# A change to a kernel

A Trainium2 kernel in raw Bass. Each change is traced through the code before it is run; then its result is given, and at the end why.

## The inputs

From the reference program:

~~~python
D_MODEL = 2048
BATCH = 1
SEQ = 512
DEPTH = 2
D_MIX = D_MODEL
N_GROUPS = 4
GROUP_W = D_MIX // N_GROUPS
ROPE_THETA = 500000.0
NORM_EPS = 1e-6
Q_BLOCK = 128
RW_HEAD = 64
RW_HEADS = GROUP_W // RW_HEAD
RW_DECAY_LORA = 32
RW_A_LORA = 32
RW_V_LORA = 32
RW_GN_EPS = 64e-5
RW_COLS = 3 * GROUP_W + RW_DECAY_LORA + RW_A_LORA
ML_HEADS = 4
ML_HEAD = GROUP_W // ML_HEADS
ML_CONV = 4
ML_CHUNK = 64
ML_COLS = 4 * GROUP_W + 2 * ML_HEADS
MLA_HEADS = 4
MLA_V = GROUP_W // MLA_HEADS
MLA_NOPE = 128
MLA_ROPE = 64
MLA_QK = MLA_NOPE + MLA_ROPE
MLA_Q_LORA = 384
MLA_KV_LORA = 256
MLA_COLS = MLA_Q_LORA + MLA_KV_LORA + MLA_ROPE
DA_HEADS = 4
DA_V = GROUP_W // DA_HEADS
DA_QK = DA_V // 2
DA_ROT = DA_QK // 4
DA_COLS = 3 * GROUP_W
IN_WIDTHS = (D_MIX, RW_COLS, ML_COLS, MLA_COLS, DA_COLS)
N_IN = sum(IN_WIDTHS)
kernel_name = 'hybrid_rwkv7_mlstm_mla_diffattn_parallel_heads'
~~~

The reference program's inputs, by name, type and shape:

~~~text
x: float32 [1, 512, 2048]
norm_g: float32 [2, 2048]
w_in: float32 [2, 2048, 7944]
w_out: float32 [2, 2048, 2048]
branch_beta: float32 [2, 4]
rw_mu: float32 [2, 1600]
rw_w0: float32 [2, 512]
rw_w_up: float32 [2, 32, 512]
rw_a0: float32 [2, 512]
rw_a_up: float32 [2, 32, 512]
rw_v0: float32 [1, 512]
rw_v_dn: float32 [1, 512, 32]
rw_v_up: float32 [1, 32, 512]
rw_k_k: float32 [2, 512]
rw_k_a: float32 [2, 512]
rw_r_k: float32 [2, 8, 64]
rw_ln_w: float32 [2, 512]
rw_ln_b: float32 [2, 512]
ml_conv_w: float32 [2, 4, 1024]
ml_conv_b: float32 [2, 1024]
ml_i_b: float32 [2, 4]
ml_f_b: float32 [2, 4]
ml_norm_g: float32 [2, 512]
mla_q_norm_g: float32 [2, 384]
mla_kv_norm_g: float32 [2, 256]
mla_w_q_b: float32 [2, 384, 768]
mla_w_kv_b: float32 [2, 256, 1024]
mla_q_g: float32 [2, 192]
mla_k_g: float32 [2, 192]
da_q_g: float32 [2, 64]
da_k_g: float32 [2, 64]
da_lq1: float32 [2, 64]
da_lk1: float32 [2, 64]
da_lq2: float32 [2, 64]
da_lk2: float32 [2, 64]
da_sub_g: float32 [2, 128]
~~~

## The kernel

This version passes the check below. Parts that the changes do not touch are left out, as marked.

~~~python
from contextlib import ExitStack
import math
import numpy as np
import concourse.bass as bass
from concourse import mybir
BF16 = mybir.dt.bfloat16
F32 = mybir.dt.float32
F32R = mybir.dt.float32r
ALU = mybir.AluOpType
ACT = mybir.ActivationFunctionType
AX = mybir.AxisListType.X
P = 128
D, T, DEPTH = 2048, 512, 2
NT = T // P
KT = D // P
G = 512
EPS = 1e-6
GN_EPS = 64e-5
HEADS = 4
RW_CHUNK = 64
NCH = T // RW_CHUNK
LEVELS = (2, 4, 8, 16, 32)
MASKED = -1e30
Z0 = 0
RW0 = D
RW_COLS = 3 * G + 64
# ... lines 27 to 29 left out
N_IN = DA0 + 3 * G
LANE = 32
PIECES = (
# ... lines 33 to 44 left out
NG = len(PIECES)
TOKEN_MAJOR = (G_MLV, G_DAV)
KV1, KPE_LORA, GATES = (4 * G_MISC + j for j in range(3))
STEPS = NG * KT
EARLY_K = 12
OUT_PARTS = ((0, EARLY_K), (EARLY_K, KT))
OUT = [(4 * q + c, c, k, k == k0, k == k1 - 1) for q, (k0, k1) in enumerate(OUT_PARTS) for c in range(4) for k in range(k0, k1)]
TAIL = 4 * (len(OUT_PARTS) - 1)
TAIL_K = KT - EARLY_K
EARLY = sum(q < TAIL for q, *_ in OUT)
ALL_STEPS = STEPS + len(OUT)
HI_FIRST, HI_LAST = 2 * KT, STEPS + EARLY + 4
N_RAW, N_SPLIT = 6, 4
SPLIT_AHEAD = STEPS + EARLY + 2
LOADED_AHEAD = SPLIT_AHEAD + N_RAW
Y_LOADS = STEPS - KT + 3 + N_RAW + N_SPLIT
def tiles_of(g):
    return 3 if g == G_MISC else 4
ROWS_OF_MEAN = (slice(0, 3), slice(3, 4))
PROJ_TILES = [(n, m) for n in range(STEPS) for m in range(tiles_of(n // KT))]
OUT_TILES = [(n, m) for n in range(STEPS, STEPS + EARLY) for m in range(4)]
FILL = dict(
    begin=4, la_first=36, la_sums=18, la_v=4, la_heads=(7, 7, 7, 7), la_qk=(17, 11, 13, 11),
    la_probs=(13, 13, 13, 13), la_turned=(3, 3, 3, 3), la_gate=(4, 4, 4, 4),
    rw_first=8, rw_lora=(10, 10, 10, 9), rw_factors=(31, 33, 33, 33), rw_turned=(3, 3, 3, 3), rw_v=(2, 2, 2, 2),
    rw_gram=(4, 4, 4, 4), rw_x=(2, 2, 2, 2), rw_level=(1, 1, 1, 1), rw_step=(1, 1, 1, 1), rw_levels=(1, 1, 1, 1),
    rw_pu=(2, 2, 2, 2), rw_local=(4, 4, 4, 4), rw_outer=(1, 1, 1, 1), rw_state=(1, 1, 1, 1), rw_state_last=(0, 0, 0, 0),
    rw_carried=(3, 3, 3, 3), rw_gate=(13, 14, 13, 12),
    ml_first=25, ml_qk=(19, 10, 10, 10), ml_s=(8, 7, 7, 6), ml_h=(14, 14, 13, 11), ml_gate=(7, 12, 12, 12),
    da_first=21, da_sums=(14, 10, 10, 10), da_scores=(6, 6, 6, 6), da_half=(12, 17, 15, 16), da_turned=(3, 3, 3, 3),
    da_osq=(3, 4, 3, 3), da_gate=(9, 10, 10, 10))
COLS, _at = {}, 0
for _name, _n in (("rw_mu", 13), ("rw_w0", 4), ("rw_a0", 4), ("rw_v0", 4), ("rw_k_k", 4), ("rw_k_a", 4),
                  ("rw_r_k", 4), ("rw_ln_w", 4), ("rw_ln_b", 4), ("ml_conv_w", 32), ("ml_conv_b", 8),
                  ("ml_norm_g", 4), ("mla_q_norm_g", 3), ("mla_kv_norm_g", 2), ("mla_q_g", 2),
                  ("mla_k_g", 2), ("da_q_g", 1), ("da_k_g", 1), ("da_q_g_swapped", 1), ("da_k_g_swapped", 1), ("da_sub_g", 1), ("norm_g", 16),
                  ("gate_bias", 1), ("lambdas", 4)):
    COLS[_name] = _at
    _at += _n
N_PAR = _at
CONST = {}
_at = 0
for _name, _n in (("ident", P), ("ones", P), ("bones", P), ("eps", 2),
                  ("mask_b", P), ("mask_k", P), ("levels", 5 * 64), ("level1", 64), ("reset", T),
                  ("eye64", 64), ("centre", P),
                  ("neg", P), ("rot_mla", 64), ("cos_mla", T), ("sin_mla", T),
                  ("cos_da", T), ("sin_da", T),
                  ("causal", P), ("sel_u", 4 * P), ("sel_f", 4 * P), ("sel_u4", 4)):
    CONST[_name] = (_at, _n)
    _at += _n
N_CONST = _at
ALWAYS = CONST["mask_b"][0]
RW_CONST = (ALWAYS, CONST["neg"][0])
LA_CONST = (CONST["rot_mla"][0], CONST["cos_da"][0])
DA_CONST = (CONST["cos_da"][0], CONST["causal"][0])
ML_CONST = (CONST["causal"][0], N_CONST)
SWAPPED = np.concatenate([np.arange(8, 16), np.arange(0, 8), np.arange(16, 64)])
def constants():
    c = np.zeros((P, N_CONST), np.float32)
    def put(name, a):
        c[:a.shape[0], CONST[name][0]:CONST[name][0] + a.shape[1]] = a
    r, q = np.arange(P)[:, None], np.arange(P)[None, :]
    put("ident", np.eye(P))
    put("ones", np.ones((P, P)))
    same = r // 64 == q // 64
    put("bones", same * 1.0)
    put("eps", np.tile(np.array([[EPS, GN_EPS]]), (P, 1)))
    s, t = r % 64, np.arange(64)[None, :]
    strict, incl = s < t, s <= t
    put("mask_b", np.concatenate([strict * 1.0, incl * -1.0], 1))
    put("mask_k", np.concatenate([strict * 1.0, incl * 1.0], 1))
    put("levels", np.concatenate([
        (s // (2 * b) == t // (2 * b)) & (s // b % 2 == 1) & (t // b % 2 == 0) for b in LEVELS], 1) * 1.0)
    put("level1", ((t == s + 1) & (s % 2 == 0)) * 1.0)
    put("reset", np.tile((np.arange(T) % RW_CHUNK != 0) * 1.0, (P, 1)))
    put("eye64", (r % 64 == np.arange(64)[None, :]) * 1.0)
    put("centre", np.eye(P) - same / 64.0)
    put("neg", (q > r) * MASKED)
    theta = np.float32(500000.0)
    def tables(rot):
        inv = theta ** (-np.arange(0, rot, 2, dtype=np.float32) / np.float32(rot))
        ang = np.arange(T, dtype=np.float32)[:, None] * inv[None, :]
        return np.cos(ang).T.astype(np.float32), np.sin(ang).T.astype(np.float32)
    cs, sn = tables(64)
    put("cos_mla", np.concatenate([cs, cs, cs, cs]))
    put("sin_mla", np.concatenate([sn, sn, sn, sn]))
    def rotation(n, half, block):
        m = np.zeros((n, n), np.float32)
        for b in range(0, n, block):
            for j in range(half):
                m[b + half + j, b + j] = -1.0
                m[b + j, b + half + j] = 1.0
        return m
    put("rot_mla", np.concatenate([rotation(64, 32, 64)] * 2))
    cs, sn = tables(16)
    cd, sd = np.ones((P, T), np.float32), np.zeros((P, T), np.float32)
# ... lines 141 to 154 left out
def parameters(given):
    table = np.zeros((P, DEPTH, N_PAR + 4), np.float32)
    def put(name, layer, values, at=0):
        first = COLS[name]
        table[at:at + values.shape[1], layer, first:first + values.shape[0]] = values.T
# ... lines 160 to 180 left out
def planned():
    left, plan = PROJ_TILES + OUT_TILES, {}
    def place(name, h=0, j=0, through=None):
        if through is None:
            n = FILL[name][h] if isinstance(FILL[name], tuple) else FILL[name]
        else:
            n = sum(step < (through + 1) * KT for step, _ in left)
        plan[name, h, j] = left[:n]
        del left[:n]
        assert name[:3] == "da_" or all(step < STEPS for step, _ in plan[name, h, j]), name
# ... lines 191 to 243 left out
PLAN = planned()
def tiles_before(g):
    return 4 * g - (g > G_MISC)
def out_end(q):
    return STEPS + sum(r <= q for r, *_ in OUT)
def z_tile(tile):
    return 4 * (G_Z_RW, G_Z_ML, G_Z_LA, G_Z_DA)[tile // 4] + tile % 4
def build(nc, a, out):
    with ExitStack() as ctx:
        def sb(name, shape, dt=F32):
            return ctx.enter_context(nc.sbuf_tensor(name, shape, dt))
        def sem(name):
            return ctx.enter_context(nc.semaphore(name))
# ... lines 257 to 269 left out
        ARENA = 24528
        arena = sb("arena", [P, ARENA])
        def carve(at, *shape):
            n = int(np.prod(shape))
            assert at + n <= ARENA, (at, n)
            v = arena[:, at:at + n]
            if len(shape) == 2:
                v = v.rearrange("p (a b) -> p a b", a=shape[0])
            if len(shape) == 3:
                v = v.rearrange("p (a b c) -> p a b c", a=shape[0], b=shape[1])
            return v
        class Region:
            def __init__(self, at=0):
                self.at = at
            def __call__(self, *shape):
                v = carve(self.at, *shape)
                self.at += int(np.prod(shape))
                return v
        def const(name, region=None, first=0):
            at, n = CONST[name]
            return (always if region is None else region)[:, at - first:at - first + n]
        ps_proj = ctx.enter_context(nc.psum_tensor("ps_proj", [P, 4, 512], F32))
        ps = ctx.enter_context(nc.psum_tensor("ps", [P, 4, 512], F32))
        p_dram = nc.dram_tensor("projected", (4 * NG, P, T), F32, kind="Internal").ap()
        y_hi_dram = nc.dram_tensor("gated_hi", (EARLY_K, P, T), F32, kind="Internal").ap()
        y_lo_dram = nc.dram_tensor("gated_lo", (EARLY_K, P, T), F32, kind="Internal").ap()
        x_dram = out[0].rearrange("(i p) d -> p i d", p=P)
        ident, ones, bones = const("ident"), const("ones"), const("bones")
        eps_col, gn_eps_col = const("eps")[:, 0:1], const("eps")[:, 1:2]
        x_tok = carve(ARENA - NT * D, NT, D)
        def col(name, j=0):
            return par[:, COLS[name] + j:COLS[name] + j + 1]
# ... lines 302 to 317 left out
        rg = Region()
        rw_const = rg(RW_CONST[1] - RW_CONST[0])
        rw_lora = rg(T + 1)
        rw_in = rg(2, T + 1)
        rw_v = rg(4, T + 1)
# ... lines 323 to 327 left out
        rw_ar = rg(NT, 2, P)
        rw_beta, rw_kappa = rg(T), rg(T)
        rw_bn_at = rg.at
        rw_bn, rw_kt = rg(T), rg(T)
        rw_bonus = rg(T)
        rw_abv = rg(NT, 2, P)
        rw_bnT, rw_ktT, rw_vT = rg(NT, P), rg(NT, P), rg(NT, P)
        rw_gb, rw_gk = rg(8, P), rg(8, P)
        rw_wup, rw_vup = rg(G), rg(G)
        rw_vdn = rg(4, 32)
        rw_z, rw_yo = rg(T), rg(T)
        rw_wl = rg(NCH)
        ml_early = rg.at
        r2 = Region(reused)
        rw_xt, rw_x, rw_y, rw_pu = r2(8, 64), r2(8, 64), r2(8, 64), r2(8, P)
        assert r2.at <= reused + 3 * T + 5 * T
        rw_gt = rw_beta.rearrange("p (c k) -> p c k", c=NCH)
        rw_wli = rw_kappa.rearrange("p (c k) -> p c k", c=NCH)
        rw_st = carve(rw_bn_at, NCH + 1, 64)
        rw_yl, rw_e, rw_vd = rw_kf, rw_w, rw_d
        y_parts = ps[:, 2:4, 256:512].rearrange("p c (i t) -> p c i t", i=NT)
        mask_b = const("mask_b", rw_const, RW_CONST[0])
        mask_k = const("mask_k", rw_const, RW_CONST[0])
        levels = const("levels", rw_const, RW_CONST[0])
        level1 = const("level1", rw_const, RW_CONST[0])
        reset = const("reset", rw_const, RW_CONST[0])
        eye64 = const("eye64", rw_const, RW_CONST[0])
        centre = const("centre", rw_const, RW_CONST[0])
        rg = Region()
        la_const = rg(LA_CONST[1] - LA_CONST[0])
        la_in = rg(5, T)
        la_pe = rg(T)
        la_p_at = rg.at
        la_sq = rg(5, T)
        la_p = carve(la_p_at, NT, T)
        la_wq, la_wq_pe = rg(3, G), rg(3, 256)
        la_wkv = rg(2, 1024)
        la_rs_at = rg.at
        la_rs = rg(2, T)
        la_rsk, la_rq = carve(la_rs_at, T), carve(la_rs_at + T, NT)
# ... lines 368 to 379 left out
        rg = Region()
# ... lines 381 to 399 left out
        rg = Region()
# ... lines 401 to 467 left out
        s_rw_factors = sem("rw_factors")
        s_rw_turned = sem("rw_turned")
        s_rw_turned_copied = sem("rw_turned_copied")
        s_rw_bonus_ready = sem("rw_bonus_ready")
        s_rw_v_turned = sem("rw_v_turned")
        s_rw_v_copied = sem("rw_v_copied")
# ... lines 474 to 559 left out
        def steps_of_weights():
            for g, pieces in enumerate(PIECES):
                for k in range(KT):
                    yield "w_in", k, pieces
            for _, c, k, *_ in OUT:
                yield "w_out", k, [(c * G, G)]
# ... lines 566 to 571 left out
        for layer in range(DEPTH + 1):
# ... lines 573 to 580 left out
            with nc.Block() as block:
# ... lines 582 to 608 left out
                def _(pool):
                    for at_all in range(tail_base + SPLIT_AHEAD if tail else 0, split_to):
# ... lines 611 to 617 left out
                        if HI_FIRST <= n < HI_LAST:
                            nc.gpsimd.tensor_scalar(hi, src, 1.0, None, ALU.mult).then_inc(s_hi_split, 1)
                            pool.wait_ge(s_hi_split, of * (HI_LAST - HI_FIRST) + n - HI_FIRST + 1)
                        else:
# ... lines 622 to 629 left out
                def _(pe):
# ... lines 631 to 660 left out
                    def out_product(n, i, bank):
                        _, _, k, first, last_k = OUT[n - STEPS]
                        w1, w2 = w_hi[:, n % N_SPLIT, :], w_lo[:, n % N_SPLIT, :]
                        y1, y2 = h_hi[:, k, i * P:(i + 1) * P], h_lo[:, k, i * P:(i + 1) * P]
                        for j, (lhsT, rhs) in enumerate(((y1, w1), (y1, w2), (y2, w1))):
                            last = mm(bank[:, i, :], lhsT, rhs, start=(first and j == 0),
                                      stop=(last_k and j == 2))
                        if i == 3:
                            last.then_inc(s_split_used, 1)
                        elif last_k:
                            last.then_inc(s_out_done, 1)
                    def out_early(n, i):
                        q, c, k, first, _ = OUT[n - STEPS]
                        if i == 0:
                            pe.wait_ge(s_raw_split, base + n + 1)
                            if c == 0:
                                pe.wait_ge(s_y_loaded[k // 3], 32)
                        if first:
                            if q:
                                pe.wait_ge(s_out_added, tail * 16 + 4 * (q - 1) + i + 1)
                            elif i == 0:
                                pe.wait_ge(s_proj_copied, tiles_before(NG))
                        out_product(n, i, ps_proj)
                    def fill(name, h=0, j=0):
                        for n, m in PLAN[name, h, j]:
                            (project if n < STEPS else out_early)(n, m)
# ... lines 687 to 748 left out
                    def turn_probs(n, probs, pt, v, h, name):
                        for j in range(NT):
                            for i in range(j, NT):
                                last = turn(ps[:, j, i * P:(i + 1) * P], probs[:, i, j * P:(j + 1) * P], ident)
                        last.then_inc(s_probs_turned, 1)
                        fill(name, h)
                        pe.wait_ge(s_probs_t_copied, NT * (n + 1))
                        for j in range(NT):
                            last = mm(ps[:, 0, j * P:T], v[:, j, h * P:(h + 1) * P], pt[:, j, j * P:T],
                                      start=(j == 0), stop=(j == NT - 1))
                        last.then_inc(s_pv_done, 1)
# ... lines 760 to 814 left out
                    for hp in range(4):
# ... lines 816 to 818 left out
                        mm(ps[:, 0, :], rw_wup[0:32, cols], rw_lora[0:32, 1:T + 1], start=True, stop=True)
                        last = mm(ps[:, 1, :], rw_wup[32:64, cols], rw_lora[32:64, 1:T + 1], start=True, stop=True)
                        if mixes_v:
                            last = mm(ps[:, 2, :], rw_vup[64:96, cols], rw_vd[64:96, :], start=True, stop=True)
                        last.then_inc(s_rw_lora_mm, 1)
                        fill("rw_lora", hp)
                        pe.wait_ge(s_rw_kk_sq, hp + 1)
                        mm(ps[:, 3, :], bones, rw_sq, start=True, stop=True).then_inc(s_rw_kk_sum, 1)
                        fill("rw_factors", hp)
                        pe.wait_ge(s_rw_factors, hp + 1)
                        for i in range(NT):
                            turn(ps[:, 0, i * P:(i + 1) * P], rw_ar[:, i, 0, :], ident)
                            turn(ps[:, 1, i * P:(i + 1) * P], rw_bn[:, i * P:(i + 1) * P], ident)
                            turn(ps[:, 2, i * P:(i + 1) * P], rw_kt[:, i * P:(i + 1) * P], ident)
                        mm(ps[:, 3, :], bones, rw_sq, start=True, stop=True).then_inc(s_rw_turned, 1)
                        fill("rw_turned", hp)
                        pe.wait_ge(s_rw_turned_copied, 3 * hp + 1)
                        for i in range(NT):
                            last = mm(ps[:, 0, i * P:(i + 1) * P], rw_v[:, hp, 1 + i * P:1 + (i + 1) * P], centre,
                                      start=True, stop=True)
                        last.then_inc(s_rw_v_turned, 1)
                        fill("rw_v", hp)
                        pe.wait_ge(s_rw_v_copied, hp + 1)
                        halves = (slice(0, 64), slice(64, P))
                        for f, factor in enumerate((rw_beta, rw_kappa)):
                            if f:
                                pe.wait_ge(s_rw_bonus_ready, hp + 1)
                            for i in range(NT):
                                for c, chunk in enumerate(halves):
                                    for h, half in enumerate(halves):
                                        last = mm(ps[chunk, 2 * f + h, i * P:(i + 1) * P],
                                                  factor[half, i * P + 64 * c:i * P + 64 * c + 64],
                                                  rw_ar[half, i, :, chunk], start=True, stop=True)
                            last.then_inc(s_rw_gram, 1)
                        fill("rw_gram", hp)
                        pe.wait_ge(s_rw_xt_first, hp + 1)
                        swapped = ((halves[0], halves[1]), (halves[1], halves[0]))
                        for i in range(NT):
                            for q in halves:
                                mm(ps[q, 0, i * 64:(i + 1) * 64], rw_xt[q, i, :], ident[q, q], start=True, stop=True)
                        for i in range(NT):
                            for q in halves:
# ... lines 861 to 1056 left out
                def _(act):
                    counts = [0]
                    def link(ins):
                        counts[0] += 1
                        ins.then_inc(s_act_order, 1)
                        act.wait_ge(s_act_order, counts[0])
                    def evacuate(g, m):
# ... lines 1064 to 1067 left out
                        if g == G_DAV:
                            nc.scalar.activation(da_v[:, m, :], ps_proj[:, m, :], ACT.Copy).then_inc(s_proj_copied, 1)
                            return
                        if g:
                            act.wait_ge(s_stored[m], 16 * (g - (m == 3 and g > G_MISC)))
                        rows = 2 * LANE if g == G_MISC and m == 2 else P
                        nc.scalar.activation(stage[0:rows, m, :], ps_proj[0:rows, m, :], ACT.Copy).then_inc(s_proj_copied, 1)
                        act.wait_ge(s_proj_copied, tiles_before(g) + m + 1)
                        act.dma_start(p_dram[4 * g + m, 0:rows], stage[0:rows, m, :]).then_inc(s_stored[m], 16)
                    def high_part(at_all):
                        act.wait_ge(s_raw_loaded[at_all % N_RAW], raw_target[at_all])
                        if at_all >= N_SPLIT:
                            act.wait_ge(s_split_used, at_all - N_SPLIT + 1)
                        width = widths[at_all]
                        nc.scalar.activation(w_hi[:, at_all % N_SPLIT, 0:width], raw[:, at_all % N_RAW, 0:width], ACT.Copy
                                             ).then_inc(s_hi_by_act, 1)
                    def fill(name, h=0, j=0):
                        for n, m in PLAN[name, h, j]:
                            if n < STEPS and n % KT == KT - 1:
                                evacuate(n // KT, m)
                            if m == tiles_of(n // KT if n < STEPS else 0) - 1 and n + N_SPLIT < HI_FIRST:
                                high_part(base + n + N_SPLIT)
                    def wait_stored(g):
                        for m in range(4):
                            act.wait_ge(s_stored[m], 16 * (g + 1 - (m == 3 and g >= G_MISC)))
                    def load_z(tile, z):
                        act.dma_start(z, p_dram[z_tile(tile)]).then_inc(s_z_loaded, 16)
                    def tanh_z(n, z, e):
                        act.wait_ge(s_z_loaded, 16 * (n + 1))
                        if n % 4 and n < EARLY_K:
                            act.wait_ge(s_y_kept, 32 * n)
                        nc.scalar.activation(e, z, ACT.Tanh, scale=0.5).then_inc(s_z_tanh, 1)
                    def keep_y(n, tile, yo, z, e):
                        act.wait_ge(s_y_ready, n + 1)
                        if n % 4 < 3:
                            load_z(tile + 1, z)
                        act.wait_ge(s_y_halves, n + 1)
                        act.dma_start(y_hi_dram[tile], e).then_inc(s_y_kept, 16)
                        act.dma_start(y_lo_dram[tile], yo).then_inc(s_y_kept, 16)
                    def rstd(dst, src, n, eps):
                        link(nc.scalar.activation(dst, src, ACT.Ln, scale=1.0 / n, bias=eps))
                        return nc.scalar.activation(dst, dst, ACT.Exp, scale=-0.5)
                    if not tail:
                        act.dma_start(always[:], a["const"][:, 0:ALWAYS]).then_inc(s_setup, 16)
                        act.dma_start(neg_f32, a["const"][:, CONST["neg"][0]:CONST["neg"][0] + P]).then_inc(s_setup, 16)
                        act.dma_start(par_all[:], a["params"]).then_inc(s_params_loaded, 16)
                    squares = [0]
                    def square_x(i, c, n):
                        squares[0] += 1
                        nc.scalar.activation(x_junk[:, 0:n], x_tok[:, i, c * n:(c + 1) * n], ACT.Square,
                                             accum_out=ms_parts[:, i, c:c + 1]).then_inc(s_x_squared, 1)
                        act.wait_ge(s_x_squared, squares[0])
                    def root_of_mean(n, tiles):
                        act.wait_ge(s_x_squares, n + 1)
                        nc.scalar.activation(rs_x[:, tiles], ms[:, tiles], ACT.Sqrt, scale=1.0 / D, bias=EPS).then_inc(s_x_mean, 1)
                    def copy_mean(n, tiles):
                        cols = slice(tiles.start * P, tiles.stop * P)
                        act.wait_ge(s_rs_mm, n + 1)
                        nc.scalar.activation(rs_b[:, cols], ps_proj[:, n, cols], ACT.Copy).then_inc(s_rs_ready, 1)
                    def keep_x(c, tiles=slice(0, NT)):
                        act.wait_ge(s_out_added, 4 * c + tiles.stop)
                        act.dma_start(x_dram[:, tiles, c * G:(c + 1) * G], x_tok[:, tiles, c * G:(c + 1) * G]
                                      ).then_inc(s_out_kept, 16)
# ... lines 1131 to 1168 left out
                    for k in range(KT):
                        if tail and k == N_SPLIT:
                            keep_x(3)
                        act.wait_ge(s_h_scaled, k + 1)
                        nc.scalar.activation(h_hi[:, k, :], h_whole[:, k % 4, :], ACT.Copy).then_inc(s_h_hi_ready, 1)
                        if not tail and k + 1 < N_SPLIT:
                            high_part(base + k + 1)
                        if k > 3:
                            fill("begin", 0, k)
                    act.dma_start(la_const, a["const"][:, LA_CONST[0]:LA_CONST[1]]).then_inc(s_la_loaded, 16)
                    for k in range(3):
                        by_head = a["mla_w_q_b"][layer, k * P:(k + 1) * P, :].rearrange("p (h c) -> p h c", h=HEADS)
# ... lines 1181 to 1199 left out
                    for i in range(NT):
                        act.wait_ge(s_la_v_mm, i + 1)
                        nc.scalar.activation(la_v[:, i, :], ps[:, i, :], ACT.Copy).then_inc(s_la_v_copied, 1)
                    fill("la_v")
                    def copy_turned(n, pt, name):
                        act.wait_ge(s_probs_turned, n + 1)
                        for j in range(NT):
                            nc.scalar.activation(pt[:, j, j * P:T], ps[:, j, j * P:T], ACT.Copy).then_inc(s_probs_t_copied, 1)
                        fill(name, n % HEADS)
                    for h in range(HEADS):
# ... lines 1210 to 1215 left out
                        if h % 2 == 0:
                            link(nc.scalar.activation(la_qp, ps[:, 1, :], ACT.Copy, scale=col("mla_q_g", 1)))
                        nc.scalar.activation(la_k, ps[:, 2, :], ACT.Copy, scale=col("mla_k_g")).then_inc(s_la_heads_copied, 1)
                        fill("la_heads", h)
                        act.wait_ge(s_la_sums, h + 2)
# ... lines 1221 to 1238 left out
                    act.wait_ge(s_y_kept, 32 * 4)
                    act.dma_start(rw_const, a["const"][:, RW_CONST[0]:RW_CONST[1]]).then_inc(s_rw_first_loaded, 16)
                    act.dma_start(rw_wup[0:32, :], a["rw_w_up"][layer]).then_inc(s_rw_first_loaded, 16)
                    act.dma_start(rw_wup[32:64, :], a["rw_a_up"][layer]).then_inc(s_rw_first_loaded, 16)
                    if mixes_v:
                        act.dma_start(rw_vup[64:96, :], a["rw_v_up"][layer - 1]).then_inc(s_rw_first_loaded, 16)
                        act.dma_start(rw_vdn, a["rw_v_dn"][layer - 1].rearrange("(k p) r -> p k r", p=P)).then_inc(s_rw_first_loaded, 16)
                    act.dma_start(ml_const, a["const"][:, ML_CONST[0]:ML_CONST[1]]).then_inc(s_ml_gate_loaded, 16)
                    act.wait_ge(s_ml_gate_cleared, 1)
                    by_lane = p_dram[GATES, 0:2 * LANE].rearrange("(j r) t -> r j t", j=2)
# ... lines 1249 to 1251 left out
                    wait_stored(G_V)
                    act.dma_start(rw_lora[0:64, 1:T + 1], p_dram[KPE_LORA, 64:P]).then_inc(s_rw_first_loaded, 16)
                    act.dma_start(rw_v[:, 0:2, 1:T + 1], p_dram[4 * G_V:4 * G_V + 2].rearrange("j p t -> p j t")).then_inc(s_rw_first_loaded, 16)
                    act.dma_start(rw_v[:, 2:4, 1:T + 1], p_dram[4 * G_V + 2:4 * G_V + 4].rearrange("j p t -> p j t")).then_inc(s_rw_first_loaded, 16)
                    act.wait_ge(s_ml_gate_abs, 1)
                    link(nc.scalar.activation(ml_sg[32:36, :], ml_sg[32:36, :], ACT.Exp, scale=-1.0))
                    nc.scalar.activation(ml_sg[32:36, :], ml_sg[32:36, :], ACT.Ln, bias=1.0).then_inc(s_ml_gate_log, 1)
                    act.wait_ge(s_rw_shifted, 1)
                    nc.scalar.activation(rw_lora[0:32, 1:T + 1], rw_lora[0:32, 1:T + 1], ACT.Tanh).then_inc(s_rw_lora_tanh, 1)
                    fill("to_k")
                    wait_stored(G_K)
# ... lines 1263 to 1267 left out
                    for hp in range(4):
# ... lines 1269 to 1283 left out
                        nc.scalar.activation(rw_nr, ps[:, 3, :], ACT.Sqrt).then_inc(s_rw_kk_root, 1)
                        fill("rw_factors", hp)
                        act.wait_ge(s_rw_turned, hp + 1)
                        if hp < 3:
                            act.dma_start(rw_in[:, 0, 1:T + 1], p_dram[4 * G_R + hp + 1]).then_inc(s_rw_rk_loaded, 16)
                            act.dma_start(rw_in[:, 1, 1:T + 1], p_dram[4 * G_K + hp + 1]).then_inc(s_rw_rk_loaded, 16)
                        turned_ar = ps[:, 0, :].rearrange("p (i h k) -> p i h k", i=NT, h=2)
                        link(nc.scalar.activation(rw_abv[:, :, 0, 0:64], turned_ar[:, :, 0, :], ACT.Copy))
                        link(nc.scalar.activation(rw_abv[0:64, :, 1, 0:64], turned_ar[64:P, :, 1, :], ACT.Copy))
                        nc.scalar.activation(rw_abv[64:P, :, 1, 0:64], turned_ar[0:64, :, 1, :], ACT.Copy).then_inc(s_rw_turned_copied, 1)
                        nc.scalar.activation(rw_bnT, ps[:, 1, :].rearrange("p (i c) -> p i c", i=NT), ACT.Copy).then_inc(s_rw_turned_copied, 1)
                        nc.scalar.activation(rw_ktT, ps[:, 2, :].rearrange("p (i c) -> p i c", i=NT), ACT.Copy).then_inc(s_rw_turned_copied, 1)
                        fill("rw_turned", hp)
                        act.wait_ge(s_rw_v_turned, hp + 1)
                        nc.scalar.activation(rw_vT, ps[:, 0, :].rearrange("p (i c) -> p i c", i=NT), ACT.Copy).then_inc(s_rw_v_copied, 1)
                        fill("rw_v", hp)
                        fill("rw_gram", hp)
                        act.wait_ge(s_rw_xt_turned, hp + 1)
                        for h in range(2):
                            nc.scalar.activation(rw_x[:, 4 * h:4 * h + 4, :], ps[:, h, 0:256].rearrange("p (i c) -> p i c", i=NT), ACT.Copy).then_inc(s_rw_x_ready, 1)
                        act.wait_ge(s_rw_x_first, hp + 1)
                        for h in range(2):
                            nc.scalar.activation(rw_abv[:, :, h, 64:P], ps[:, 2 + h, 256 * h:256 * h + 256].rearrange("p (i c) -> p i c", i=NT), ACT.Copy).then_inc(s_rw_x_ready, 1)
                        nc.scalar.activation(rw_xt[:, 4:8, :], ps[:, 3, 0:256].rearrange("p (i c) -> p i c", i=NT), ACT.Copy).then_inc(s_rw_x_ready, 1)
                        fill("rw_x", hp)
                        n_levels = len(LEVELS)
                        for lv in range(n_levels):
                            if lv:
                                act.wait_ge(s_rw_xt_mm, n_levels * hp + lv)
                                xt = rw_xt.rearrange("p (h i) c -> p h (i c)", h=2)
                                nc.scalar.activation(xt, ps[:, 2:4, 0:256], ACT.Copy).then_inc(s_rw_xt_stepped, 1)
                            fill("rw_level", hp, lv)
                            if lv < n_levels - 1:
                                fill("rw_step", hp, lv)
                        fill("rw_levels", hp)
                        act.wait_ge(s_rw_pu_mm, hp + 1)
                        nc.scalar.activation(rw_pu[:, 0:4, :], ps[:, 0, :].rearrange("p (i c) -> p i c", i=NT), ACT.Copy).then_inc(s_rw_pu_ready, 1)
                        fill("rw_pu", hp)
                        fill("rw_outer", hp)
                        act.wait_ge(s_rw_local, hp + 1)
                        for q in range(2):
                            nc.scalar.activation(rw_st[:, 1 + q:NCH + 1:2, :], ps[:, q, :].rearrange("p (i s c) -> p i s c", i=NT, s=2)[:, :, 1, :], ACT.Copy).then_inc(s_rw_h_copied, 1)
                        fill("rw_local", hp)
                        for c in range(1, NCH - 1):
# ... lines 1328 to 1346 left out
                    def load_ml_qk(h):
                        act.dma_start(ml_in[:, 0, 3:T + 3], p_dram[4 * G_MLQ + h]).then_inc(s_ml_qk_loaded, 16)
                        act.dma_start(ml_in[:, 1, 3:T + 3], p_dram[4 * G_MLK + h]).then_inc(s_ml_qk_loaded, 16)
                    def load_ml_o(h):
                        act.dma_start(ml_o, p_dram[4 * G_MLO + h]).then_inc(s_ml_o_loaded, 16)
# ... lines 1352 to 1384 left out
                    def load_da_qk(h):
                        act.dma_start(da_in[:, 0, :], p_dram[4 * G_DAQ + h]).then_inc(s_da_loaded, 16)
                        act.dma_start(da_in[:, 1, :], p_dram[4 * G_DAK + h]).then_inc(s_da_loaded, 16)
                    def load_da_swapped(h):
                        for b in (0, 64):
                            for to, of in ((b, b + 8), (b + 8, b)):
                                act.dma_start(da_sw[to:to + 8], p_dram[4 * G_DAQ + h:4 * G_DAK + h + 1:4, of:of + 8].rearrange("s p t -> p s t")
                                              ).then_inc(s_da_swapped, 16)
                    def square_qk(h):
                        act.wait_ge(s_da_loaded, 32 * (h + 1))
                        link(nc.scalar.activation(da_sq, da_in, ACT.Square))
                        link(nc.scalar.activation(da_g[:, 0, :], da_in[:, 0, :], ACT.Copy, scale=col("da_q_g")))
                        nc.scalar.activation(da_g[:, 1, :], da_in[:, 1, :], ACT.Copy, scale=col("da_k_g")).then_inc(s_da_squared, 1)
                        if h < HEADS - 1:
                            act.wait_ge(s_da_squared, h + 1)
                            load_da_qk(h + 1)
                    fill("to_dak")
                    wait_stored(G_DAK)
                    load_da_qk(0)
                    act.dma_start(da_const, a["const"][:, DA_CONST[0]:DA_CONST[1]]).then_inc(s_da_first_loaded, 16)
                    act.dma_start(x_tok, x_dram if tail else a["x"][0].rearrange("(i p) d -> p i d", p=P)
                                  ).then_inc(s_x_prefetched, 16)
# ... lines 1407 to 1444 left out
                def _(dve):
                    counts = [0]
                    v = nc.vector
                    def link(ins):
                        counts[0] += 1
                        ins.then_inc(s_dve_order, 1)
                        dve.wait_ge(s_dve_order, counts[0])
                    MUL, ADD, SUB, MAX, MIN = ALU.mult, ALU.add, ALU.subtract, ALU.max, ALU.min
# ... lines 1453 to 1465 left out
                    def add_tile(q, i, bank):
                        if i < 3:
                            dve.wait_ge(s_out_done, (3 * (q - TAIL) if q >= TAIL else 12 * tail + 3 * q) + i + 1)
                        else:
                            dve.wait_ge(s_split_used, (tail_base if q >= TAIL else base) + out_end(q))
                        part = x_tok[:, i, (q % 4) * G:(q % 4 + 1) * G]
                        v.tensor_tensor(part, part, bank[:, i, :], ADD).then_inc(s_out_added, 1)
                    if not tail:
                        dve.wait_ge(s_setup, 32)
                        v.tensor_copy(mask_ident, ident).then_inc(s_masks_ready, 1)
                        v.tensor_copy(neg, neg_f32).then_inc(s_masks_ready, 1)
                        dve.wait_ge(s_masks_ready, 2)
# ... lines 1478 to 1489 left out
                    def inverse_root(n, tiles):
                        n_tiles = tiles.stop - tiles.start
                        dve.wait_ge(s_x_squared, 12 + tiles.stop if tail else 2 * tiles.stop)
                        v.tensor_reduce(ms[:, tiles], ms_parts[:, tiles, 0:pieces_of_x], AX, ADD).then_inc(s_x_squares, 1)
                        dve.wait_ge(s_x_mean, n + 1)
                        link(v.reciprocal(rs_x[:, tiles], rs_x[:, tiles]))
                        v.tensor_tensor(rs_diag[:, tiles, :], ident[:, None, :].to_broadcast([P, n_tiles, P]), rs_x[:, tiles, None].to_broadcast([P, n_tiles, P]), MUL).then_inc(s_rs_diag, 1)
                    if tail:
                        for c in range(3):
# ... lines 1499 to 1508 left out
                    def scale_h(k):
                        dve.wait_ge(s_x_turned, k + 1)
                        if k >= 4:
                            dve.wait_ge(s_h_split, k - 3)
                        v.scalar_tensor_tensor(out=h_whole[:, k % 4, :], in0=ps[:, k % 4, :], scalar=col("norm_g", k), in1=rs_b, op0=MUL, op1=MUL).then_inc(s_h_scaled, 1)
# ... lines 1514 to 1521 left out
                    link(v.tensor_tensor(la_sq, la_in, la_in, MUL))
                    v.tensor_scalar(la_peg, la_pe, col("mla_k_g", 1), None, MUL).then_inc(s_la_squared, 1)
                    link(v.scalar_tensor_tensor(out=la_pesq, in0=la_pe, scalar=0.5, in1=la_pe, op0=MUL, op1=MUL))
                    dve.wait_ge(s_la_rs_ready, 1)
# ... lines 1526 to 1534 left out
                    def row_maxima(mx, banks, scales):
                        for b, i in banks:
                            link(v.tensor_reduce(mx[:, b:b + 1], ps[:, b, 0:(i + 1) * P], AX, MAX))
                        return v.scalar_tensor_tensor(out=mx, in0=mx, scalar=-1.0, in1=scales, op0=MUL, op1=MUL)
# ... lines 1539 to 1567 left out
                    def shift(x, mu, rows_=slice(0, P)):
                        link(v.tensor_tensor(rw_d[rows_, :], x[rows_, 0:T], x[rows_, 1:T + 1], SUB))
                        return v.scalar_tensor_tensor(out=x[rows_, 1:T + 1], in0=rw_d[rows_, :],
                                                      scalar=mu[rows_, :], in1=x[rows_, 1:T + 1], op0=MUL, op1=ADD)
# ... lines 1572 to 1584 left out
                    dve.wait_ge(s_rw_first_loaded, 16 * rw_loads)
                    shift(rw_lora, col("rw_mu", 12), slice(0, 64)).then_inc(s_rw_shifted, 1)
                    dve.wait_ge(s_rw_shifted, 1)
                    for j in range(4):
# ... lines 1589 to 1595 left out
                    for hp in range(4):
# ... lines 1597 to 1624 left out
                        link(v.tensor_tensor(rw_ar[:, :, 0, :], rw_wm.rearrange(by_tile, i=NT), rw_kk.rearrange(by_tile, i=NT), MUL))
                        link(v.tensor_tensor(rw_ar[:, :, 1, :], rw_w.rearrange(by_tile, i=NT), r.rearrange(by_tile, i=NT), MUL))
                        link(v.scalar_tensor_tensor(out=rw_beta, in0=rate, scalar=1.0, in1=rw_kk, op0=ADD, op1=MUL))
                        link(v.scalar_tensor_tensor(out=rw_beta, in0=rw_beta, scalar=0.5, in1=rw_wi, op0=MUL, op1=MUL))
                        link(v.tensor_tensor(rw_kappa, rw_kf, rw_wi, MUL))
                        by_chunk = "p (c t) -> p c t"
                        link(v.tensor_copy(rw_wl, rw_w.rearrange(by_chunk, c=NCH)[:, :, 63]))
                        last_w = rw_wl[:, :, None].to_broadcast([P, NCH, 64])
                        link(v.scalar_tensor_tensor(out=rw_bn.rearrange(by_chunk, c=NCH), in0=rw_beta.rearrange(by_chunk, c=NCH), scalar=-1.0, in1=last_w, op0=MUL, op1=MUL))
                        v.tensor_tensor(rw_kt.rearrange(by_chunk, c=NCH), rw_kappa.rearrange(by_chunk, c=NCH), last_w, MUL).then_inc(s_rw_factors, 1)
                        dve.wait_ge(s_rw_turned, hp + 1)
                        v.tensor_tensor(rw_bonus, ps[:, 3, :], vv, MUL).then_inc(s_rw_bonus_ready, 1)
                        by_chunk_rows = "p (i c) -> p i c"
                        for f, (dst, mask) in enumerate(((rw_gb, mask_b), (rw_gk, mask_k))):
                            dve.wait_ge(s_rw_gram, 2 * hp + f + 1)
                            for h in range(2):
                                ins = v.tensor_tensor(dst[:, 4 * h:4 * h + 4, :], ps[:, 2 * f + h, :].rearrange(by_chunk_rows, i=NT), mask[:, None, :].to_broadcast([P, NT, P]), MUL)
                                if f and h:
                                    ins.then_inc(s_rw_gram_masked, 1)
                                else:
                                    link(ins)
                            if f == 0:
                                link(v.tensor_tensor(rw_xt, rw_gb[:, :, 0:64], level1[:, None, :].to_broadcast([P, 8, 64]), MUL))
                                v.tensor_tensor(rw_xt, eye64[:, None, :].to_broadcast([P, 8, 64]), rw_xt, SUB).then_inc(s_rw_xt_first, 1)
                        n_levels = len(LEVELS)
                        for lv in range(n_levels):
                            level_mask = levels[:, lv * 64:(lv + 1) * 64]
                            dve.wait_ge(s_rw_levelled, n_levels * hp + lv + 1)
                            by_head = "p (h i) c -> p h i c"
                            v.tensor_tensor(rw_y.rearrange(by_head, h=2), ps[:, 0:2, 0:256].rearrange("p h (i c) -> p h i c", i=NT), level_mask[:, None, None, :].to_broadcast([P, 2, NT, 64]), MUL).then_inc(s_rw_level_masked, 1)
                            if lv < n_levels - 1:
                                dve.wait_ge(s_rw_x_mm, (n_levels - 1) * hp + lv + 1)
# ... lines 1657 to 1693 left out
                    def convolve(h):
                        dve.wait_ge(s_ml_qk_loaded, 32 * (h + 1))
                        for s, n in ((0, h), (1, 4 + h)):
                            link(v.tensor_scalar(ml_acc[:, s, :], ml_in[:, s, 3:T + 3], col("ml_conv_w", 24 + n), col("ml_conv_b", n), MUL, ADD))
                            for tap in (2, 1, 0):
                                ins = v.scalar_tensor_tensor(out=ml_acc[:, s, :], in0=ml_in[:, s, tap:tap + T], scalar=col("ml_conv_w", 8 * tap + n), in1=ml_acc[:, s, :], op0=MUL, op1=ADD)
                                if s and not tap:
                                    ins.then_inc(s_ml_conv, 1)
                                else:
                                    link(ins)
# ... lines 1704 to 1738 left out
                    def split_y(k, y):
                        link(v.tensor_copy(h_hi[:, k, :], y))
                        v.tensor_tensor(h_lo[:, k, :], y, h_hi[:, k, :].bitcast(F32), SUB).then_inc(s_y_split, 1)
                    def fill(name, h=0, j=0):
                        for n, i in PLAN[name, h, j]:
                            if n >= STEPS:
                                q, _, _, _, last_k = OUT[n - STEPS]
                                if last_k:
                                    if q == 0 and i == 0:
                                        dve.wait_ge(s_x_prefetched, 16)
                                    add_tile(q, i, ps_proj)
# ... lines 1750 to 1793 left out
_INS = ["x", "w_in", "w_out", "rw_w_up", "rw_a_up", "rw_v_dn", "rw_v_up", "mla_w_q_b", "mla_w_kv_b"]
_OUT = ((1, T, D), "float32")
def kernel(**inputs):
# ... lines 1797 to 1803 left out
    for name, a in given.items():
        arrays[f"in_{name}_dram"] = a
        args[name] = nc.dram_tensor(f"in_{name}_dram", a.shape, mybir.dt.from_np(a.dtype), kind="ExternalInput").ap()
    out = nc.dram_tensor("out_0_dram", _OUT[0], mybir.dt.from_np(np.dtype(_OUT[1])), kind="ExternalOutput").ap()
# ... lines 1808 to 1811 left out
~~~

## The check

Each version is built for the chip and then run in the instruction-level simulator with its race detector on. The run must end, and the outputs must be finite and agree with the reference within bounds. A version can fail by a data race, a semaphore race, a deadlock, NaN or inf, wrong values, a read of memory that it has not written, or a refusal by the build. The simulator fills memory that was never written with NaN and refuses most reads of bytes that still belong to an earlier tile.

## Change 1, to the kernel above

~~~diff
--- before.py
+++ after.py
@@ -66,7 +66,7 @@
 FILL = dict(
     begin=4, la_first=36, la_sums=18, la_v=4, la_heads=(7, 7, 7, 7), la_qk=(17, 11, 13, 11),
     la_probs=(13, 13, 13, 13), la_turned=(3, 3, 3, 3), la_gate=(4, 4, 4, 4),
-    rw_first=8, rw_lora=(10, 10, 10, 9), rw_factors=(31, 33, 33, 33), rw_turned=(3, 3, 3, 3), rw_v=(2, 2, 2, 2),
+    rw_first=8, rw_lora=(10, 10, 10, 9), rw_factors=(31, 33, 33, 33), rw_turned=(3, 3, 3, 3), rw_v=(4, 4, 4, 4),
     rw_gram=(4, 4, 4, 4), rw_x=(2, 2, 2, 2), rw_level=(1, 1, 1, 1), rw_step=(1, 1, 1, 1), rw_levels=(1, 1, 1, 1),
     rw_pu=(2, 2, 2, 2), rw_local=(4, 4, 4, 4), rw_outer=(1, 1, 1, 1), rw_state=(1, 1, 1, 1), rw_state_last=(0, 0, 0, 0),
     rw_carried=(3, 3, 3, 3), rw_gate=(13, 14, 13, 12),
@@ -86,7 +86,7 @@
 _at = 0
 for _name, _n in (("ident", P), ("ones", P), ("bones", P), ("eps", 2),
                   ("mask_b", P), ("mask_k", P), ("levels", 5 * 64), ("level1", 64), ("reset", T),
-                  ("eye64", 64), ("centre", P),
+                  ("eye64", 64),
                   ("neg", P), ("rot_mla", 64), ("cos_mla", T), ("sin_mla", T),
                   ("cos_da", T), ("sin_da", T),
                   ("causal", P), ("sel_u", 4 * P), ("sel_f", 4 * P), ("sel_u4", 4)):
@@ -118,7 +118,6 @@
     put("level1", ((t == s + 1) & (s % 2 == 0)) * 1.0)
     put("reset", np.tile((np.arange(T) % RW_CHUNK != 0) * 1.0, (P, 1)))
     put("eye64", (r % 64 == np.arange(64)[None, :]) * 1.0)
-    put("centre", np.eye(P) - same / 64.0)
     put("neg", (q > r) * MASKED)
     theta = np.float32(500000.0)
     def tables(rot):
@@ -337,6 +336,7 @@
         rw_vdn = rg(4, 32)
         rw_z, rw_yo = rg(T), rg(T)
         rw_wl = rg(NCH)
+        rw_vmean = rg(NT, 2)
         ml_early = rg.at
         r2 = Region(reused)
         rw_xt, rw_x, rw_y, rw_pu = r2(8, 64), r2(8, 64), r2(8, 64), r2(8, P)
@@ -352,7 +352,6 @@
         level1 = const("level1", rw_const, RW_CONST[0])
         reset = const("reset", rw_const, RW_CONST[0])
         eye64 = const("eye64", rw_const, RW_CONST[0])
-        centre = const("centre", rw_const, RW_CONST[0])
         rg = Region()
         la_const = rg(LA_CONST[1] - LA_CONST[0])
         la_in = rg(5, T)
@@ -834,10 +833,10 @@
                         fill("rw_turned", hp)
                         pe.wait_ge(s_rw_turned_copied, 3 * hp + 1)
                         for i in range(NT):
-                            last = mm(ps[:, 0, i * P:(i + 1) * P], rw_v[:, hp, 1 + i * P:1 + (i + 1) * P], centre,
-                                      start=True, stop=True)
+                            last = turn(ps[:, 0, i * P:(i + 1) * P], rw_v[:, hp, 1 + i * P:1 + (i + 1) * P], ident)
                         last.then_inc(s_rw_v_turned, 1)
                         fill("rw_v", hp)
+                        pe.wait_ge(s_rw_turned_copied, 3 * hp + 3)
                         pe.wait_ge(s_rw_v_copied, hp + 1)
                         halves = (slice(0, 64), slice(64, P))
                         for f, factor in enumerate((rw_beta, rw_kappa)):
@@ -1294,8 +1293,6 @@
                         nc.scalar.activation(rw_bnT, ps[:, 1, :].rearrange("p (i c) -> p i c", i=NT), ACT.Copy).then_inc(s_rw_turned_copied, 1)
                         nc.scalar.activation(rw_ktT, ps[:, 2, :].rearrange("p (i c) -> p i c", i=NT), ACT.Copy).then_inc(s_rw_turned_copied, 1)
                         fill("rw_turned", hp)
-                        act.wait_ge(s_rw_v_turned, hp + 1)
-                        nc.scalar.activation(rw_vT, ps[:, 0, :].rearrange("p (i c) -> p i c", i=NT), ACT.Copy).then_inc(s_rw_v_copied, 1)
                         fill("rw_v", hp)
                         fill("rw_gram", hp)
                         act.wait_ge(s_rw_xt_turned, hp + 1)
@@ -1634,6 +1631,11 @@
                         v.tensor_tensor(rw_kt.rearrange(by_chunk, c=NCH), rw_kappa.rearrange(by_chunk, c=NCH), last_w, MUL).then_inc(s_rw_factors, 1)
                         dve.wait_ge(s_rw_turned, hp + 1)
                         v.tensor_tensor(rw_bonus, ps[:, 3, :], vv, MUL).then_inc(s_rw_bonus_ready, 1)
+                        dve.wait_ge(s_rw_v_turned, hp + 1)
+                        v_turned = ps[:, 0, :].rearrange("p (i h c) -> p i h c", i=NT, h=2)
+                        link(v.tensor_reduce(rw_vmean, v_turned, AX, ADD))
+                        v.scalar_tensor_tensor(out=rw_vT.rearrange("p i (h c) -> p i h c", h=2), in0=rw_vmean[:, :, :, None].to_broadcast([P, NT, 2, 64]),
+                                               scalar=-1.0 / 64, in1=v_turned, op0=MUL, op1=ADD).then_inc(s_rw_v_copied, 1)
                         by_chunk_rows = "p (i c) -> p i c"
                         for f, (dst, mask) in enumerate(((rw_gb, mask_b), (rw_gk, mask_k))):
                             dve.wait_ge(s_rw_gram, 2 * hp + f + 1)
~~~

### Trace

**Step 1. The hunks.**
- `FILL`: `rw_v` goes from (2, 2, 2, 2) to (4, 4, 4, 4), so 8 more projection tiles are consumed in the rw loop of each layer.
- `CONST`: `centre` (128 columns) leaves the table. Every later offset and `RW_CONST[1]` fall by 128.
- `constants()`: the `put` of `centre` goes.
- rw region: `rw_vmean = rg(NT, 2)` is added, 8 fp32 per partition.
- The view `centre` is removed.
- PE: four products into `ps[:, 0]` become four `turn`s with `ident`, and a wait `s_rw_turned_copied >= 3 * hp + 3` is added after `fill("rw_v")`.
- ACT: the wait on `s_rw_v_turned` and the copy into `rw_vT` with its increment of `s_rw_v_copied` go.
- DVE: a wait on `s_rw_v_turned`, a reduce into `rw_vmean` and a `scalar_tensor_tensor` into `rw_vT` with the increment are added.

**Step 2. The plan.** Does the longer fill break a step bound? PE and ACT both walk `PLAN["rw_v", hp, 0]`, so their tile orders stay equal. The only printed assertion in `planned` says that a non-da name holds steps below `STEPS`. The rw and ml names move 8 tiles later in `left`, and groups demanded by name are reached by the `through` form, which takes only what is still missing and so shrinks by what was taken before. Whether the slack before `to_dak` is at least 8 tiles is in the left-out part of `planned`. No printed line shows an overrun.

**Step 3. Constant offsets.** `const("neg")` loads use `CONST["neg"][0]`, and the region constants subtract their own first column. The array from `constants()` has `N_CONST` columns, also 128 fewer. `ALWAYS` is before `centre` and stays. `rw_const` is carved as `RW_CONST[1] - RW_CONST[0]` and its DMA covers the same span, so the sizes agree. `same` is still used by `bones`. The printed readers of `centre` were the view and the one product, both gone.

**Step 4. The arena.** rw buffers before `rw_vmean` slide down 128 floats; `ml_early` slides down 120. The rw area therefore shrinks and no sum grows. `rw_vmean` is carved before `ml_early = rg.at`, so an ml buffer starting at `ml_early` does not share its bytes. `r2` starts at `reused`, which lies among the earlier rw buffers and moves with them. The placement of the early ml buffers against LA is left out.

**Step 5. The arithmetic.** Before, `rw_v.T @ centre` with `centre = I - same / 64` gave, for each token, each channel minus the mean of its block of 64. Now bank 0 holds for tile i the 128 channels of 128 tokens, at columns 128i..128i+127. The view `p (i h c) -> p i h c` with h=2 gives c=64. For i=0, h=1 it covers columns 64..127, the second head. The reduce over X sums 64 channels, giving [128, 4, 2], the shape of `rw_vmean`. The second instruction computes `sum * (-1/64) + v`. That is v minus the mean. Sign and scale agree, and `rw_vT` viewed as [128, 4, 2, 64] puts each element where the old copy did.

**Step 6. Operand legality.** Both instructions read fp32 from bank 0. The reduce has one PSUM input. The other has in0 in SBUF and in1 in PSUM, one PSUM tensor only, which the Trainium skill's PSUM page permits. Its output is in SBUF. Are three free dimensions allowed in `scalar_tensor_tensor`? The printed `tensor_tensor` into `rw_y` uses [P, 2, NT, 64]; the other instruction is printed with at most two free dimensions. Here in0 has steps (2, 1, 0), collapsible to 8 by 64, while in1 and out are contiguous runs of 512. The Trainium skill does not say what limit this instruction has, so a doubt remains but no rule is broken. All operands start at partition 0, in one quadrant.

**Step 7. Bank 0 before the turns.** At hp=0, ACT reads bank 0 three times. The first two are linked and the third increments `s_rw_turned_copied` to 1. PE waits for 1 and then writes bank 0. Meanwhile ACT may read banks 1 and 2, and DVE bank 3 for the bonus: different banks. At hp=3 the wait is 10, which is 9 earlier increments plus the bank 0 copy. This holds on every trip.

**Step 8. Bank 0 during the mean.** DVE waits `s_rw_v_turned >= hp + 1`, incremented by the last turn; matmuls complete in program order, so all four tiles are in. Can ACT be in bank 0? Its next `ps[:, 0]` read follows `s_rw_xt_turned`, sent by PE after the gram. PE's fill writes `ps_proj`, which is separate. The reduce passes through `link`, so `rw_vmean` has landed before it is read as in0, the same-engine read that would otherwise be stale.

**Step 9. What ACT's removed copy guaranteed.** Its increment followed the copies from banks 1 and 2 in ACT order, so one wait covered them. DVE's increment does not. Gram f=0, h=1 writes bank 1, and f=1, h=0 writes bank 2. The new PE wait for `3 * hp + 3` (3, 6, 9, 12) covers both copies, and also `rw_bnT` and `rw_ktT` for later products. Bank 3 keeps `s_rw_bonus_ready`. Bank 0 is released by `s_rw_v_copied` from the last DVE reader, its linked predecessor already complete. The suspected race is closed by that added wait.

**Step 10. Reuse of SBUF.** `rw_vT` at hp=1 is overwritten after `s_rw_v_turned >= 2`, behind every PE product of hp=0. `rw_vmean` at hp=1 is overwritten after PE passed `s_rw_v_copied >= 1`, and DVE saw `s_rw_gram` after that, so the old read is complete. At hp=0, LA bytes beneath `rw_vT` used by ACT are ordered by ACT's `s_rw_turned_copied`, then PE, then DVE.

**Step 11. Cycles.** PE sends `s_rw_v_turned` after ACT's ar copies and its tiles of `fill("rw_turned")`; ACT gets those copies from `s_rw_turned`. DVE sends `s_rw_bonus_ready` before its new wait. PE's four fill tiles need ACT's evacuations and Pool's splits; ACT now reaches `fill("rw_v")` without waiting on DVE. PE then needs DVE, which waits on nothing later of PE. Counts of `s_rw_v_copied` are 1..4 per layer, one incrementing engine. There is no cycle.

**Step 12. Weighing.** The riskiest new access is the gram write into banks 1 and 2, closed by `pe.wait_ge(s_rw_turned_copied, 3 * hp + 3)`. Next is the DVE read of bank 0, closed by `s_rw_v_turned` and `s_rw_v_copied`. What remains open is a build refusal, through the plan's unseen bounds or the pattern rank. The forecast is that the version passes.

Verdict before the run: it passes the check (chance of passing: 82 in 100).

### Result

The version passed the check. It also gave the right result on a Trainium2 chip.

## Why change 1 passed

A near version failed with a data race:

~~~text
PsumBankConflict: PSUM bank conflict (core 0): PE WRITE(ps) and the earlier Activation READ(ps) both use PSUM bank 5, partitions 0-31, and nothing orders them: the earlier instruction is Activation instruction #237 and engine PE is only synchronized with Activation instructions through #236.
Prior Instruction I-9220 : ACT Activation out=[dt.float32@arena_set+16071:[[24528, 128], [1, 512]]] in=[dt.float32@ps_set+512:[[2048, 128], [1, 512]], 0, 1, 0] func=ActivationFunctionType.Copy  update:S[rw_turned_copied]++1
[cut]
~~~

From that version to this one:

~~~diff
--- before.py
+++ after.py
@@ -837,4 +837,5 @@
                         last.then_inc(s_rw_v_turned, 1)
                         fill("rw_v", hp)
+                        pe.wait_ge(s_rw_turned_copied, 3 * hp + 3)
                         pe.wait_ge(s_rw_v_copied, hp + 1)
                         halves = (slice(0, 64), slice(64, P))
~~~

The change moves the `rw_vT` write from ACT to DVE. The removed ACT copy came after ACT's reads of `ps[:, 1, :]` and `ps[:, 2, :]`, so its `s_rw_v_copied` increment also told PE that those reads were over. DVE's increment does not. DVE waits for `s_rw_v_turned`, which PE sends after only `3 * hp + 1`, the bank 0 copy.

PE's gram products then write `ps[chunk, 2 * f + h, ...]`: `ps` bank 1 at f=0, h=1 and bank 2 at f=1, h=0. The line `pe.wait_ge(s_rw_turned_copied, 3 * hp + 3)` holds PE until both reads have completed.

The near version lacks only that line. Its message names an ACT Copy reading `ps_set+512` with 512 elements, PSUM bank 5 (`ps_proj` fills the first four), and updating `rw_turned_copied`: the `rw_bnT` copy, #237. PE is synchronized only through #236, likely the last `rw_abv` copy, which is what `3 * hp + 1` covers. The PE write is likely the first f=0, h=1 gram product; the message does not name it.

The rule is in the PSUM page of the Trainium skill: guard PSUM by bank and quadrant across engines. The message applies it. The chip result for this version is given; no chip result is shown for the near version.

The trace in hindsight. Step 9 decided it: it names the ordering that the removed ACT copy gave, the banks 1 and 2 that gram writes, and the wait for 3, 6, 9, 12 that replaces it. The near version's message confirms bank 1 of `ps`. No step that bears on the verdict is false. Step 2 is loose in one figure: the shift grows by 2 tiles at each `rw_v` fill, so the rw names after the first one move by 2 to 8 tiles and those before it do not move; only what follows the last `rw_v`, through the ml names, moves by the full 8. Step 2 rests on left-out lines of `planned`, and step 10's hp=0 case on left-out LA lines. The result settles two open doubts: the plan with 8 more tiles builds, and this `scalar_tensor_tensor`, written with three free dimensions of which in0's collapse to 8 by 64 and those of in1 and out to one run of 512, with a stride-0 in0 and in1 in PSUM, was accepted and gave right values in simulator and on the chip.

To carry over. When a PSUM evacuation moves from one engine to another, list every earlier read of the old engine that its semaphore also covered, and check that for each bank the next matmuls write a wait still covers those reads.
